# A change to a kernel

A Trainium2 kernel in raw Bass for eight cores. Each change is traced through the code before it is run; then its result is given, and at the end why.

## The reference

~~~python
import jax, jax.numpy as jnp
from jax import lax
import numpy as np
D_MODEL = 1024
BATCH = 8
SEQ = 4096
DEPTH = 2
N_EVEN = (DEPTH + 1) // 2
N_ODD = DEPTH // 2
EPS = 1e-6
A_WIDTH = D_MODEL // 2
CONV_WIDTH = 3
B_WIDTH = D_MODEL // 2
HG_HEADS = 4
HG_DK = B_WIDTH // HG_HEADS
HG_DV = B_WIDTH // HG_HEADS
HG_CHUNK = 64
IN0_SIZES = (A_WIDTH, A_WIDTH, A_WIDTH, B_WIDTH, B_WIDTH, B_WIDTH, B_WIDTH)
IN0_COLS = sum(IN0_SIZES)
IN0_SPLITS = tuple(int(s) for s in np.cumsum(IN0_SIZES)[:-1])
GM_WIDTH = D_MODEL
GM_GROUPS = 4
GM_CHUNK = 128
D_FF = 4 * D_MODEL
kernel_name = "hybrid_conv_hgrn2_gmlp_adaln"
def rmsnorm(x, g):
    xf = x.astype(jnp.float32)
    inv = lax.rsqrt(jnp.mean(xf * xf, axis=-1, keepdims=True) + EPS)
    return (xf * inv).astype(x.dtype) * g
def layernorm(x, g, b):
    xf = x.astype(jnp.float32)
    mu = jnp.mean(xf, axis=-1, keepdims=True)
    xc = xf - mu
    inv = lax.rsqrt(jnp.mean(xc * xc, axis=-1, keepdims=True) + EPS)
    return (xc * inv).astype(x.dtype) * g + b
def ada_modulation(c, w, b):
    m = jnp.einsum('bd,de->be', jax.nn.silu(c), w) + b
    return jnp.split(m[:, None, :], 6, axis=-1)
def short_conv_mixer(gate_b, gate_c, h, w_conv, b_conv):
    z = gate_c * h
    s = z.shape[1]
    zp = jnp.pad(z, ((0, 0), (CONV_WIDTH - 1, 0), (0, 0)))
    conv = b_conv
    for tap in range(CONV_WIDTH):
        conv = conv + zp[:, tap:tap + s, :] * w_conv[tap]
    return gate_b * conv
def hgrn2_mixer(q, f_logit, i, g, lower_bound, gain):
    f32 = jnp.float32
    bsz, s, _ = q.shape
    n_chunks = s // HG_CHUNK
    lb = lower_bound.astype(f32)
    f = lb + (1.0 - lb) * jax.nn.sigmoid(f_logit.astype(f32))
    log_f = jnp.log(f)
    k = 1.0 - f
    def to_chunks(t, d):
        return t.reshape(bsz, n_chunks, HG_CHUNK, HG_HEADS, d).transpose(1, 0, 3, 2, 4)
    qc = to_chunks(q.astype(f32), HG_DK)
    kc = to_chunks(k, HG_DK)
    lfc = to_chunks(log_f, HG_DK)
    vc = to_chunks(i.astype(f32), HG_DV)
    causal = jnp.tril(jnp.ones((HG_CHUNK, HG_CHUNK), dtype=bool))[:, :, None]
    def step(state, inp):
        qb, kb, lfb, vb = inp
        cum = jnp.cumsum(lfb, axis=2)
        o_inter = jnp.einsum('bhck,bhkv->bhcv', qb * jnp.exp(cum), state)
        diff = cum[:, :, :, None, :] - cum[:, :, None, :, :]
        decay = jnp.exp(jnp.where(causal, diff, -jnp.inf))
        scores = jnp.einsum('bhtk,bhtsk,bhsk->bhts', qb, decay, kb)
        o_intra = jnp.einsum('bhts,bhsv->bhtv', scores, vb)
        last = cum[:, :, -1:, :]
        k_dec = kb * jnp.exp(last - cum)
        new_state = (jnp.exp(last[:, :, 0, :])[..., None] * state
                     + jnp.einsum('bhck,bhcv->bhkv', k_dec, vb))
        return new_state, o_inter + o_intra
    s0 = jnp.zeros((bsz, HG_HEADS, HG_DK, HG_DV), f32)
    _, o = lax.scan(step, s0, (qc, kc, lfc, vc))
    o = o.transpose(1, 0, 3, 2, 4).reshape(bsz, s, HG_HEADS, HG_DV)
    o = o * lax.rsqrt(jnp.mean(o * o, axis=-1, keepdims=True) + EPS)
    o = o.reshape(bsz, s, HG_HEADS * HG_DV) * gain.astype(f32) * jax.nn.silu(g.astype(f32))
    return o.astype(q.dtype)
def spatial_gating_mixer(z, ln_g, ln_b, w_s, b_s):
    u, v = jnp.split(z, 2, axis=-1)
    v = layernorm(v, ln_g, ln_b)
    bsz, s, e = v.shape
    vc = v.reshape(bsz, s // GM_CHUNK, GM_CHUNK, GM_GROUPS, e // GM_GROUPS)
    mask = jnp.tril(jnp.ones((GM_CHUNK, GM_CHUNK), dtype=w_s.dtype))
    w = w_s * mask
    mixed = jnp.einsum('gts,bnsgd->bntgd', w, vc) + b_s.T[None, None, :, :, None]
    return u * mixed.reshape(bsz, s, e)
def setup_inputs(seed: int = 0) -> dict:
    key = jax.random.key(seed)
    ks = jax.random.split(key, 24)
    nrm = jax.random.normal
    D = D_MODEL
    inp = {}
    inp["x"] = nrm(ks[0], (BATCH, SEQ, D), jnp.float32)
    inp["c"] = nrm(ks[1], (BATCH, D), jnp.float32)
    inp["ada_w"] = nrm(ks[2], (DEPTH, D, 6 * D), jnp.float32) * D ** -0.5
    inp["ada_b"] = nrm(ks[3], (DEPTH, 6 * D), jnp.float32) * 0.02
    inp["norm_mix_g"] = 1.0 + 0.02 * nrm(ks[4], (DEPTH, D), jnp.float32)
    inp["norm_ffn_g"] = 1.0 + 0.02 * nrm(ks[5], (DEPTH, D), jnp.float32)
    inp["w_in0"] = nrm(ks[6], (N_EVEN, D, IN0_COLS), jnp.float32) * D ** -0.5
    inp["conv_w"] = nrm(ks[7], (N_EVEN, CONV_WIDTH, A_WIDTH), jnp.float32) * CONV_WIDTH ** -0.5
    inp["conv_b"] = 0.02 * nrm(ks[8], (N_EVEN, A_WIDTH), jnp.float32)
    inp["hg_lb"] = 0.5 * nrm(ks[9], (DEPTH + 1, B_WIDTH), jnp.float32)
    inp["hg_gain"] = 1.0 + 0.02 * nrm(ks[10], (N_EVEN, B_WIDTH), jnp.float32)
    inp["w_out0"] = nrm(ks[11], (N_EVEN, A_WIDTH + B_WIDTH, D), jnp.float32) * (A_WIDTH + B_WIDTH) ** -0.5
    inp["w_in1"] = nrm(ks[12], (N_ODD, D, 2 * GM_WIDTH), jnp.float32) * D ** -0.5
    inp["b_in1"] = 0.02 * nrm(ks[13], (N_ODD, 2 * GM_WIDTH), jnp.float32)
    inp["gm_ln_g"] = 1.0 + 0.02 * nrm(ks[14], (N_ODD, GM_WIDTH), jnp.float32)
    inp["gm_ln_b"] = 0.02 * nrm(ks[15], (N_ODD, GM_WIDTH), jnp.float32)
    inp["gm_ws"] = nrm(ks[16], (N_ODD, GM_GROUPS, GM_CHUNK, GM_CHUNK), jnp.float32) * GM_CHUNK ** -0.5
    inp["gm_bs"] = 1.0 + 0.02 * nrm(ks[17], (N_ODD, GM_GROUPS, GM_CHUNK), jnp.float32)
    inp["w_out1"] = nrm(ks[18], (N_ODD, GM_WIDTH, D), jnp.float32) * GM_WIDTH ** -0.5
    inp["w_ff1"] = nrm(ks[19], (DEPTH, D, D_FF), jnp.float32) * D ** -0.5
    inp["w_ff2"] = nrm(ks[20], (DEPTH, D_FF, D), jnp.float32) * D_FF ** -0.5
    inp["final_g"] = 1.0 + 0.02 * nrm(ks[21], (D,), jnp.float32)
    return inp
def reference(x, c, ada_w, ada_b, norm_mix_g, norm_ffn_g, w_in0, conv_w, conv_b,
              hg_lb, hg_gain, w_out0, w_in1, b_in1, gm_ln_g, gm_ln_b, gm_ws, gm_bs,
              w_out1, w_ff1, w_ff2, final_g):
    lower_bounds = jnp.cumsum(jax.nn.softmax(hg_lb.astype(jnp.float32), axis=0), axis=0)
    for layer in range(DEPTH):
        sh1, sc1, g1, sh2, sc2, g2 = ada_modulation(c, ada_w[layer], ada_b[layer])
        h = rmsnorm(x, norm_mix_g[layer]) * (1.0 + sc1) + sh1
        j = layer // 2
        if layer % 2 == 0:
            p = jnp.einsum('bsd,de->bse', h, w_in0[j])
            a_b, a_c, a_h, b_q, b_f, b_i, b_g = jnp.split(p, IN0_SPLITS, axis=-1)
            y_a = short_conv_mixer(a_b, a_c, a_h, conv_w[j], conv_b[j])
            y_b = hgrn2_mixer(b_q, b_f, b_i, b_g, lower_bounds[layer], hg_gain[j])
            y = jnp.einsum('bse,ed->bsd', jnp.concatenate([y_a, y_b], axis=-1), w_out0[j])
        else:
            z = jax.nn.gelu(jnp.einsum('bsd,de->bse', h, w_in1[j]) + b_in1[j])
            y = spatial_gating_mixer(z, gm_ln_g[j], gm_ln_b[j], gm_ws[j], gm_bs[j])
            y = jnp.einsum('bse,ed->bsd', y, w_out1[j])
        x = x + g1 * y
        h = rmsnorm(x, norm_ffn_g[layer]) * (1.0 + sc2) + sh2
        hid = jnp.square(jax.nn.relu(jnp.einsum('bsd,df->bsf', h, w_ff1[layer])))
        x = x + g2 * jnp.einsum('bsf,fd->bsd', hid, w_ff2[layer])
    return rmsnorm(x, final_g)
~~~

## The kernel

This version passes the check below. Parts that the changes do not touch are left out, as marked.

~~~python
import contextlib
import numpy as np
import concourse.bass as bass
import concourse.mybir as mybir
from concourse.bass_utils import run_bass_kernel_spmd
F32 = mybir.dt.float32
BF16 = mybir.dt.bfloat16
AF = mybir.ActivationFunctionType
ALU = mybir.AluOpType
D = 1024
S = 4096
TT = 512
NT = S // TT
# ... lines 14 to 26 left out
V_LNB = 192
# ... lines 28 to 58 left out
        self.last = None
# ... lines 60 to 64 left out
class Prog:
# ... lines 66 to 77 left out
    def dsem(self):
        n = len(self.dsems)
        if n == len(self.handles):
            self.handles.append(self.stack.enter_context(self.nc.semaphore("d%d" % n)))
        d = DSem(self.handles[n], n)
        self.dsems.append(d)
# ... lines 84 to 101 left out
    def op(self, q, fn, reads=(), writes=(), cost=0.1, dsem=None, table=None, nbytes=0, after=()):
# ... lines 103 to 106 left out
        for b in reads:
            assert b.w is not None or b.lo < 0, b.name
            if b.w is not None:
                preds.add(b.w)
            for x in b.over:
                if x.w is not None:
                    preds.add(x.w)
        for b in writes:
            if b.w is not None:
                preds.add(b.w)
            preds.update(b.r)
            for x in b.over:
                if x.w is not None:
                    preds.add(x.w)
                preds.update(x.r)
        if dsem is not None:
            if dsem.last is not None:
                preds.add(dsem.last)
            dsem.last = o.i
# ... lines 126 to 133 left out
        for b in reads:
            if b.w != o.i:
                b.r.append(o.i)
# ... lines 137 to 142 left out
        o.take = []
        o.holds = set(b.hold for b in list(reads) + list(writes) if b.hold is not None)
        for n in sorted(o.holds):
            if not self.banks[n].users:
                o.take.append(n)
            self.banks[n].users.append(o.i)
        for p in o.preds:
            self.ops[p].succs.append(o.i)
        self.ops.append(o)
# ... lines 152 to 154 left out
    def schedule(self):
# ... lines 156 to 168 left out
        for o in ops:
            if o.npred == 0:
                future[o.q].append((0.0, o.key, o.i))
        left = len(ops)
        while left:
            best = None
            for q in ENGINES:
                if avail[q]:
                    t = free[q]
                elif future[q]:
# ... lines 179 to 209 left out
            if q == "act" and o.table is not None and o.table != table:
                table = o.table
                order[q].append(("table", table))
# ... lines 213 to 222 left out
            for n in o.holds:
                busers[n] -= 1
                b = where[n]
                blast[b].append(o.i)
# ... lines 227 to 229 left out
            order[q].append(("op", o))
            glob.append(o)
            left -= 1
            for s_ in o.succs:
                x = ops[s_]
                x.npred -= 1
                if x.npred == 0:
# ... lines 237 to 242 left out
                    future[x.q].append((r, x.key, x.i))
# ... lines 244 to 246 left out
    def place_waits(self, glob, order):
# ... lines 248 to 252 left out
        for n, o in enumerate(glob):
# ... lines 254 to 256 left out
            for p in sorted(o.preds, key=lambda p: -pos[p]):
# ... lines 258 to 263 left out
                w.append((s, v))
# ... lines 265 to 278 left out
        for q in ENGINES:
            lst = []
            for kind, x in order[q]:
                if kind == "table":
                    lst.append(("t", x))
# ... lines 284 to 287 left out
                for s, v in best.items():
                    lst.append(("w", self.handle(s), v))
                if x.dsem is None:
                    lst.append(("o", x.fn, self.sem[q], 1))
                else:
                    lst.append(("o", x.fn, x.dsem.h, 16))
            self.q[q] = lst
        for q in ENGINES:
            if count[q]:
                self.q["sp"].append(("w", self.sem[q], count[q]))
        for d in self.dsems:
            if d.count:
                self.q["sp"].append(("w", d.h, d.count))
    def handle(self, s):
        return self.sem[s[1]] if s[0] == "q" else self.dsems[s[1]].h
    def emit(self, qn, eng):
        for th in self.q[qn]:
            if th[0] == "w":
                eng.wait_ge(th[1], th[2])
            elif th[0] == "t":
# ... lines 308 to 310 left out
SLOT = 8192
AR = 51680 * 4
KB = 1024
def build_program(ntiles=NT):
# ... lines 315 to 330 left out
    with contextlib.ExitStack() as stack:
        sems = {q: stack.enter_context(nc.semaphore("q_" + q)) for q in ENGINES}
        sb = lambda name, shape, dtype: stack.enter_context(nc.sbuf_tensor("sb_" + name, shape, dtype))
# ... lines 334 to 336 left out
        onesD = sb("onesD", [128, 128], BF16)
# ... lines 338 to 345 left out
        ps = stack.enter_context(nc.psum_tensor("ps", [128, 8, 512], F32))
# ... lines 347 to 350 left out
        def record(P):
# ... lines 352 to 355 left out
            b_consts, b_vcol, b_small, b_sil, b_lb = Buf("consts"), Buf("vcol"), Buf("small"), Buf("sil"), Buf("lb")
            b_mod = [[Buf("mod%d_%d" % (l, g)) for g in range(6)] for l in range(2)]
            b_s1 = [[Buf("s1_%d_%d" % (l, w)) for w in range(2)] for l in range(2)]
            xsb = [[Buf("xs%d_%d" % (t, c)) for c in range(8)] for t in range(NT)]
            def view(off, shape, dtype):
# ... lines 361 to 364 left out
                assert off % 4 == 0 and off + sz <= AR, (off, sz)
                v = arena[0:shape[0], off // 4:(off + sz + 3) // 4]
# ... lines 367 to 371 left out
                elif len(shape) == 4:
                    v = v.rearrange("p (a b c) -> p a b c", b=shape[2], c=shape[3])
                return v, sz
            class Region:
                def __init__(self, start, end=AR):
                    self.o = int(start)
                    self.end = int(end)
                def take(self, name, shape, dtype, nbuf=1):
                    v, sz = view(self.o, shape, dtype)
                    sz = (sz + 31) // 32 * 32
                    per = sz // nbuf
                    bufs = [P.buf("%s%d" % (name, i), self.o + i * per, per) for i in range(nbuf)]
                    self.o += sz
                    assert self.o <= self.end, (name, self.o, self.end)
                    return v, bufs
            def mm(e, out, lhsT, rhs, start, stop, skip=False):
                return e.matmul(out, lhsT, rhs, start=start, stop=stop, skip_group_check=skip)
            def act(out, in_, func, reads, writes, cost=0.6, table=None, bias=None, scale=1.0):
                if bias is None:
                    f = lambda e: e.activation(out=out, in_=in_, func=func, scale=scale)
                else:
                    f = lambda e: e.activation(out=out, in_=in_, func=func, bias=bias, scale=scale)
                return P.op("act", f, reads, writes, cost, table=table)
            def tt(out, in0, in1, op, reads, writes, cost=0.68, q="dve"):
                return P.op(q, lambda e: e.tensor_tensor(out=out, in0=in0, in1=in1, op=op), reads, writes, cost)
            def stt(out, in0, scalar, in1, op0, op1, reads, writes, cost=0.75):
                return P.op("dve", lambda e: e.scalar_tensor_tensor(out=out, in0=in0, scalar=scalar, in1=in1, op0=op0,
                                                                    op1=op1), reads, writes, cost)
# ... lines 400 to 405 left out
            def dma(q, out, in_, reads, writes, ds, nbytes, after=()):
                return P.op(q, lambda e: e.dma_start(out=out, in_=in_), reads, writes, 0.4, dsem=ds, nbytes=nbytes,
                            after=after)
# ... lines 409 to 412 left out
            def group8(bk, lhs, rhs, reads, n=8, start=True, stop=True, cost=1.73):
                pairs = [(lhs(k), rhs(k)) for k in range(n)]
                def f(e):
                    ins = None
                    for k, (a, b) in enumerate(pairs):
                        ins = mm(e, ps[:, bk, :], a, b, start and k == 0, stop and k == n - 1)
                    return ins
                return P.op("pe", f, reads, [bank[bk]], cost)
# ... lines 421 to 425 left out
            def vc(base, i):
                return vcol[:, base + i:base + i + 1]
            wslot = [P.buf("wslot%d" % k, k * SLOT, SLOT) for k in range(16)]
            wds = [P.dsem() for _ in range(16)]
            wlast = []
            def pool_dma(out, in_, reads, writes, ds, nbytes):
                o = dma("pool", out, in_, reads, writes, ds, nbytes, after=[wlast[-4]] if len(wlast) >= 4 else [])
                wlast.append(o)
# ... lines 434 to 444 left out
            RS = Region(196 * 1024)
# ... lines 446 to 448 left out
            P.op("dve", lambda e: e.tensor_copy(out=identb[:], in_=ident), [b_consts], [b_small], 0.2)
            memset(epsc[:], EPS, [b_small])
            memset(onesD[:], 1.0 / D, [b_small])
            memset(ones128[:], 1.0 / 128, [b_small])
            for t in range(2):
                bk = next_main()
                P.op("pe", lambda e, t=t, bk=bk: e.transpose(out=ps[:, bk, 0:128], in_=vrow[:, t, :], identity=ident),
                     [b_vrow, b_consts], [bank[bk]], 0.3)
                P.op("dve", lambda e, t=t, bk=bk: e.tensor_copy(out=vcol[:, t * 128:(t + 1) * 128], in_=ps[:, bk, 0:128]),
                     [bank[bk]], [b_vcol], 0.3)
            act(siluc[:], vcol[:, V_C:V_C + 8], AF.Silu, [b_vcol], [b_sil], 0.25, T_SILU)
            act(etmp[:, 0:12], vcol[:, V_HGLB:V_HGLB + 12], AF.Exp, [b_vcol], [b_lb], 0.25, T_EXP)
            tt(etmp[:, 12:16], etmp[:, 0:4], etmp[:, 4:8], ALU.add, [b_lb], [b_lb], 0.1)
            tt(etmp[:, 12:16], etmp[:, 12:16], etmp[:, 8:12], ALU.add, [b_lb], [b_lb], 0.1)
            P.op("dve", lambda e: e.reciprocal(out=etmp[:, 12:16], in_=etmp[:, 12:16]), [b_lb], [b_lb], 0.1)
            tt(lbc[:, 0:4], etmp[:, 0:4], etmp[:, 12:16], ALU.mult, [b_lb], [b_lb], 0.1)
            ts(lbc[:, 4:8], lbc[:, 0:4], -0.5, 0.5, ALU.mult, ALU.add, [b_lb], [b_lb], 0.1)
            ts(lbc[:, 8:12], lbc[:, 0:4], 0.5, 0.5, ALU.mult, ALU.add, [b_lb], [b_lb], 0.1)
# ... lines 467 to 470 left out
            def ada_piece(l, pc, ap, b, ds):
# ... lines 472 to 474 left out
                def f(e):
                    ins = None
                    for es in range(2):
                        for kc in range(8):
                            ins = mm(e, ps[:, bk, es:es + 1], ap[:, kc, es * 128:(es + 1) * 128], siluc[:, kc:kc + 1],
# ... lines 480 to 484 left out
                tt(modc[:, col:col + 2], ps[:, bk, 0:2], vcol[:, V_ADAB + col:V_ADAB + col + 2], ALU.add,
                   [bank[bk], b_vcol], [b_mod[l][grp]], 0.15)
                if pc % 4 == 3 and grp in (1, 4):
# ... lines 488 to 490 left out
                    stt(s1c[:, o:o + 8], modc[:, l * 48 + grp * 8:l * 48 + grp * 8 + 8], 1.0, vcol[:, base:base + 8],
                        ALU.add, ALU.mult, [b_mod[l][grp], b_vcol], [b_s1[l][w]], 0.15)
            RM = Region(72 * KB, 144 * KB)
# ... lines 494 to 511 left out
            RM = Region(144 * KB, 160 * KB)
# ... lines 513 to 515 left out
            RM = Region(160 * KB, 176 * KB)
            xr, xrb = RM.take("xr", [128, 8, TT], F32, 8)
            RM = Region(176 * KB)
# ... lines 519 to 521 left out
            RM = Region(186.25 * KB)
# ... lines 523 to 533 left out
            xls = [P.dsem() for _ in range(8)]
            xss = [P.dsem() for _ in range(8)]
            nx = {}
            def x_load(ring, src, sbufs, c, t):
# ... lines 538 to 541 left out
                dma("sp", xr[:, s, :], src[c, :, t * TT:(t + 1) * TT], sbufs, [xrb[s]], xls[s], 1 << 18)
                return s
            def norm_a(t, src, sb_of, xr, xrb, sq, sqb, bk=None):
                for c in range(8):
                    s = x_load((xr, xrb, 0), src, sb_of(t, c), c, t)
                    act(sq[:, c, :], xr[:, s, :], AF.Square, [xrb[s]], [sqb[c]])
                if bk is None:
                    bk = next_main()
                group8(bk, lambda k: onesD[:], lambda k: sq[:, k, :], [b_small] + sqb)
                return bk
            def norm_inv(bk, invB, b_inv):
                act(invB, ps[:, bk, :], AF.Ln, [bank[bk], b_small], [b_inv], 0.7, T_EXP, epsc[:, 0:1])
                act(invB, invB, AF.Exp, [b_inv], [b_inv], 0.6, T_EXP, scale=-0.5)
            def norm_b(l, which, t, src, sb_of, xr, xrb, h, hb, invB, b_inv, tmp, tmpb):
                sh = 0 if which == 0 else 3
                for c in range(8):
                    s = x_load((xr, xrb, 0), src, sb_of(t, c), c, t)
                    tb = c % 2
                    tt(tmp[:, tb, :], xr[:, s, :], invB, ALU.mult, [xrb[s], b_inv], [tmpb[tb]])
                    act(h[:, c, :], tmp[:, tb, :], AF.Identity, [tmpb[tb], b_mod[l][sh], b_s1[l][which]], [hb[c]], 0.75,
                        bias=mod(l, sh, c), scale=scol(l, which, c))
            def norm(l, which, t, src, sb_of, xr, xrb, h, hb, invB, b_inv, tmp, tmpb):
                norm_inv(norm_a(t, src, sb_of, xr, xrb, h, hb), invB, b_inv)
                norm_b(l, which, t, src, sb_of, xr, xrb, h, hb, invB, b_inv, tmp, tmpb)
            def m0_norm(t):
                p = t % 2
                norm(0, 0, t, x_d, lambda t, c: [], xr, xrb, hTs[p], hTbs[p],
                     invB, b_inv, tmp, tmpb)
            WV, WF, WQ, WG, WC, WH, WB, WO0, WO1 = range(9)
            win = {k: slot_view(k, "k") for k in range(9)}
            def m0_proj(t, slot, j, after=()):
# ... lines 573 to 575 left out
                group8(bk, lambda k: w[:, k, j * 128:(j + 1) * 128], lambda k: hTs[p][:, k, :],
                       [wslot[slot]] + hTbs[p] + list(after))
                return bk
            def m0_v(t, g):
                p = t % 2
                bk = next_main()
                w = win[WV]
                group8(bk, lambda k: hTs[p][:, k, g * 128:(g + 1) * 128], lambda k: w[:, k, :],
                       [wslot[WV]] + hTbs[p])
                act(vts[p][:, g, :], ps[:, bk, :], AF.Copy, [bank[bk]], [vtbs[p][g]])
            def m0_f(t, j):
                s = (j % 2) * 5
                bk = m0_proj(t, WF, j)
                act(G[:, s, :], ps[:, bk, :], AF.Tanh, [bank[bk]], [Gb[s]], table=T_SILU, scale=0.5)
            def m0_g(t, j):
                bk = m0_proj(t, WG, j)
                act(sg[:, j, :], ps[:, bk, :], AF.Silu, [bank[bk]], [sgb[j]], table=T_SILU)
            def c8(ap, t=64):
                return ap.rearrange("p (c t) -> p c t", t=t)
            def m0_gates(t, j):
# ... lines 596 to 604 left out
                ts(a2, a0, -1.0, 1.0, ALU.mult, ALU.add, [b0], [b2])
                P.op("dve", lambda e: e.tensor_tensor_scan(out=a3, data0=cmask, data1=a1, initial=0.0, op0=ALU.mult,
                                                           op1=ALU.add), [b1, b_consts], [b3], 1.22)
# ... lines 608 to 611 left out
                tt(v16(a0), v16(a3), v16(a3)[:, :, 31:32].to_broadcast([128, 16, 32]), ALU.subtract, [b3], [b0])
                act(a0, a0, AF.Exp, [b0], [b0], table=T_EXP, scale=-1.0)
                v4 = lambda ap: ap.rearrange("p (c h t) -> p h c t", h=2, t=32)
                tt(el[:, u, :], c8(a4)[:, :, 31], c8(a4)[:, :, 63], ALU.mult, [b4], [elb[u]], 0.1)
                tt(KO(0), v4(a2), v4(a1), ALU.mult, [b2, b1], [Kb[u]])
                tt(KO(512), v4(a2), v4(a0), ALU.mult, [b2, b0], [Kb[u]])
                tt(KS0, KD0, c8(a4)[:, :, 63:64].to_broadcast([128, 8, 32]), ALU.mult,
                   [Kb[u], b4], [Kb[u]], 0.4)
                bk = m0_proj(t, WQ, j, [b3])
                stt(Q[:, 2 * u, :], ps[:, bk, :], la(j), a4, ALU.mult, ALU.mult, [bank[bk], b4, b_lb], [Qb[2 * u]])
                tt(c8(Q[:, 2 * u + 1, :])[:, :, 0:32], c8(Q[:, 2 * u, :])[:, :, 32:64],
                   c8(a4)[:, :, 31:32].to_broadcast([128, 8, 32]), ALU.mult, [Qb[2 * u], b4], [Qb[2 * u + 1]], 0.4)
            def m0_unit(t, j):
# ... lines 625 to 629 left out
                psT = ps[:, BT, :].bitcast(BF16)
# ... lines 631 to 636 left out
                P.op("pe", fT, [Kb[u], b_small], [bank[BT]], 0.4)
                act(kdT[:, u, :], psT[:, 0:512], AF.Copy, [bank[BT]], [kdTb[u]])
                BSC = next_main()
                def fS(e):
                    ins = None
                    for g in range(4):
                        for I in range(2):
                            lhs = Kf[:, u * 1568 + I * 512 + g * 128:u * 1568 + I * 512 + g * 128 + 128]
                            rhs = Q4[:, 0, 2 * g:2 * g + 2, I * 32:I * 32 + 32]
                            out = ps[:, BSC, g * 128:(g + 1) * 128].rearrange("p (c t) -> p c t", t=64)[:, :, I * 32:I * 32 + 32]
                            ins = mm(e, out, lhs, rhs, True, True)
                    return ins
                P.op("pe", fS, [Kb[u], Qb[2 * u]], [bank[BSC]], 0.8)
                tt(scT[:, u, :].rearrange("p (g t) -> p g t", t=128), ps[:, BSC, :].rearrange("p (g t) -> p g t", t=128),
                   maskbd.unsqueeze(1).to_broadcast([128, 4, 128]), ALU.mult, [bank[BSC], b_consts], [scTb[u]])
                BU = [next_main(), next_main()]
                def fU(e):
                    ins = None
                    for half in range(2):
                        r0 = half * 64
                        for g in range(4):
                            ins = mm(e, ps[:, BU[half], g * 128:(g + 1) * 128], kdT[r0:r0 + 64, u, g * 128:(g + 1) * 128],
# ... lines 659 to 662 left out
                def fI(e):
                    ins = None
                    for g in range(4):
                        ins = mm(e, ps[:, BO, g * 128:(g + 1) * 128], vts[p][:, g, j * 128:(j + 1) * 128],
# ... lines 667 to 670 left out
                for c in range(8):
# ... lines 672 to 674 left out
                    stt(dst, src, el[:, u, c:c + 1], ps[:, bk, (c // 2) * 128:(c // 2) * 128 + 128], ALU.mult, ALU.add,
# ... lines 676 to 682 left out
                for part in range(2):
                    def fX(e, part=part):
                        ins = None
                        for c in range(part * 4, part * 4 + 4):
                            ins = mm(e, ps[:, BO, c * 64:(c + 1) * 64].rearrange("p (a t) -> p a t", t=32),
# ... lines 688 to 690 left out
                act(osq, ps[:, BO, :], AF.Square, [bank[BO]], [osqb])
                BZ = next_main()
                P.op("pe", lambda e: mm(e, ps[:, BZ, :], ones128[:], osq, True, True), [osqb, b_small], [bank[BZ]], 0.25)
                act(invo, ps[:, BZ, :], AF.Ln, [bank[BZ], b_small], [invob], 0.7, T_EXP, epsc[:, 0:1])
                act(invo, invo, AF.Exp, [invob], [invob], 0.6, T_EXP, scale=-0.5)
                stt(t1, ps[:, BO, :], vc(V_GAIN, j), sg[:, j, :], ALU.mult, ALU.mult, [bank[BO], osqb, sgb[j], b_vcol], [t1b])
                tt(ycB[:, j, :], t1, invo, ALU.mult, [t1b, invob], [ycBb[j]])
            def m0_conv(t, j):
                p = t % 2
                r = j % 2
                bk = m0_proj(t, WC, j)
                act(acv[:, r, :], ps[:, bk, :], AF.Copy, [bank[bk]], [acvb[r]])
                bk = m0_proj(t, WH, j, [acvb[r]])
                act(zz[:, r, 0:2], hal[:, j, 0:2], AF.Copy, [halb[j]], [zzb[r]], 0.22)
                tt(zz[:, r, 2:TT + 2], ps[:, bk, :], acv[:, r, :], ALU.mult, [bank[bk], acvb[r]], [zzb[r]])
                act(acc[:, r, :], zz[:, r, 2:TT + 2], AF.Identity, [zzb[r], b_vcol], [accb[r]], 0.75, bias=vc(V_CONVB, j),
                    scale=vc(V_CONVW, 8 + j))
                act(hal[:, j, 0:2], zz[:, r, TT:TT + 2], AF.Copy, [zzb[r]], [halb[j]], 0.22)
                for tap in (1, 0):
                    stt(acc[:, r, :], zz[:, r, tap:tap + TT], vc(V_CONVW, tap * 4 + j), acc[:, r, :], ALU.mult, ALU.add,
                        [zzb[r], accb[r], b_vcol], [accb[r]])
                bk = m0_proj(t, WB, j, [zzb[r]])
                tt(ycAs[p][:, j, :], ps[:, bk, :], acc[:, r, :], ALU.mult, [bank[bk], accb[r]], [ycAbs[p][j]])
            def m0_out(t):
                p = t % 2
                for c in range(8):
                    s = x_load((xr, xrb, 4), x_d, [], c, t)
                    bk = next_main()
                    w = win[WO0 + c // 4]
                    group8(bk, lambda k: w[:, k, (c % 4) * 128:(c % 4) * 128 + 128],
                           lambda k: ycAs[p][:, k, :] if k < 4 else ycB[:, k - 4, :],
                           [wslot[WO0 + c // 4]] + ycAbs[p] + ycBb)
                    stt(xr[:, s, :], ps[:, bk, :], mod(0, 2, c), xr[:, s, :], ALU.mult, ALU.add,
# ... lines 724 to 726 left out
                v, _ = view(n * 4096, [128, 8, 256], BF16)
                b = P.buf("ada0_%d" % n, n * 4096, 4096)
                ada_piece(0, n, v, b, P.dsem())
            xst = []
            for t in range(2):
                xv, xvb = Region(G0 if t == 0 else 7 * SLOT).take("x0_%d" % t, [128, 8, TT], F32, 8)
# ... lines 733 to 739 stand in the diff
            memset(Sc[:], 0.0, Scb)
            memset(Kf, 0.0, Kb)
            for t in range(2):
                xv, xvb = xst[t]
                h, hb = hTs[t], hTbs[t]
                for c in range(8):
                    act(h[:, c, :], xv[:, c, :], AF.Square, [xvb[c]], [hb[c]])
                bk = next_main()
                group8(bk, lambda k: onesD[:], lambda k: h[:, k, :], [b_small] + hb)
                norm_inv(bk, invB, b_inv)
                for c in range(8):
                    tt(xv[:, c, :], xv[:, c, :], invB, ALU.mult, [xvb[c], b_inv], [xvb[c]])
# ... lines 752 to 763 stand in the diff
                load_w(WO0 + k, "k", wo0v[:, :, k * 512:(k + 1) * 512])
            def m0_pair(t, j):
                for i in (j, j + 1):
                    m0_f(t, i)
                for i in (j, j + 1):
                    m0_g(t, i)
            def m0_step_ada(t, k):
# ... lines 771 to 776 stand in the diff
                v1 = wff1_d[l].rearrange("(kc p) e -> p kc e", p=128)
                v2 = wff2_d[l].rearrange("(fc p) d -> p fc d", p=128)
                ho, xo = (144, 128) if final else (128, 144)
                hid, hidb = Region(ho * KB).take("hid%d" % l, [128, 16, TT], BF16, 16)
                xa0, xab0 = Region(xo * KB).take("fx0%d" % l, [128, 8, TT], F32, 8)
                R = Region(160 * KB)
# ... lines 783 to 795 stand in the diff
                    ads = [P.dsem(), P.dsem()]
                lsem = [[P.dsem() for _ in range(4)] for _ in range(2)]
                ssem = [[P.dsem() for _ in range(4)] for _ in range(2)]
                def load(t):
                    xa, xab = xas[t % 2], xabs[t % 2]
                    for q in range(4):
                        dma("sp", xa[:, 2 * q:2 * q + 2, :],
                            xs_d[2 * q:2 * q + 2, :, t * TT:(t + 1) * TT].rearrange("c p t -> p c t"),
                            xsb[t][2 * q:2 * q + 2], xab[2 * q:2 * q + 2], lsem[t % 2][q], 1 << 19)
# ... lines 805 to 813 stand in the diff
                        tb = c % len(tmb)
                        tt(tm[:, tb, :], xa[:, c, :], inv, ALU.mult, [xab[c], invb_], [tmb[tb]])
                        act(h[:, c, :], tm[:, tb, :], AF.Identity, [tmb[tb], b_mod[l][3], b_s1[l][1]], [hb[c]], 0.75,
                            bias=mod(l, 3, c), scale=scol(l, 1, c))
                def ff1(t, half):
                    for fl in range(16):
# ... lines 820 to 822 left out
                        group8(bk, lambda k: w[:, k, (fc % 4) * 128:(fc % 4) * 128 + 128], lambda k: h[:, k, :],
                               [wslot[m1s[fc // 4]]] + hb)
                        r = fl % 2
                        act(rt[:, r, :], ps[:, bk, :], AF.Relu, [bank[bk]], [rtb[r]])
                        tt(hid[:, fl, :], rt[:, r, :], rt[:, r, :], ALU.mult, [rtb[r]], [hidb[fl]], 0.43)
                def ff2(t, half):
                    xa, xab = xas[t % 2], xabs[t % 2]
                    for c in range(8):
                        bk = next_main()
                        for part in range(2):
                            def lhs(k, part=part):
                                fl = part * 8 + k
                                return w2[half * 4 + fl // 4][:, fl % 4, c * 128:(c + 1) * 128]
                            group8(bk, lhs, lambda k, part=part: hid[:, part * 8 + k, :],
                                   [wslot[m2s[half * 4 + part * 2 + i]] for i in range(2)] + hidb[part * 8:part * 8 + 8],
                                   start=part == 0, stop=part == 1)
# ... lines 839 to 845 stand in the diff
                        dma("sp", dst[2 * q:2 * q + 2, :, t * TT:(t + 1) * TT].rearrange("c p t -> p c t"),
                            xa[:, 2 * q:2 * q + 2, :], xab[2 * q:2 * q + 2], bufs[2 * q:2 * q + 2],
                            ssem[t % 2][q], 1 << 19)
# ... lines 849 to 855 stand in the diff
                        stt(xa[:, c, :], xa[:, c, :], vc(V_FING, c), fiv, ALU.mult, ALU.mult,
                            [xab[c], fivb, b_vcol], [xab[c]])
                    store(t, out_d, [Buf("o") for _ in range(8)])
                def pre():
                    P.key_shift = -300
                    load(0)
                    norm_f(0)
                    P.key_shift = 0
                def run(hook):
# ... lines 865 to 869 left out
                    for t in range(NT):
# ... lines 871 to 873 left out
                        if t + 1 < NT:
# ... lines 875 to 878 left out
                        if t + 1 < NT:
                            norm_f(t + 1)
                        if t == NT - 1 and hook is not None:
                            hook()
                        ff2(t, 1)
                        if final:
                            final_norm(t)
                        else:
                            store(t, xs_d, xsb[t])
                return pre, run
            def m1():
# ... lines 890 to 899 stand in the diff
                uT, ub = R.take("u", [128, 8, TT], BF16, 8)
                ym, ymb = R.take("ym", [128, 8, TT], BF16, 8)
                R = Region(128 * KB)
                gv, gvb = R.take("gv", [128, 8, 512], F32, 8)
                xr, xrb = R.take("m1x", [128, 8, TT], F32, 8)
                h1, hb1 = R.take("m1h1", [128, 8, TT], BF16, 8)
                t1, t1b = R.take("m1t", [128, 2, TT], F32, 2)
                R = Region(176 * KB)
                h0, hb0 = R.take("m1h0", [128, 8, TT], BF16, 8)
                hs, hbs = [h0, h1], [hb0, hb1]
                wmT, (wmb,) = R.take("wmT", [128, 4, 128], BF16)
                onb, (onbb,) = R.take("onb", [128, 128], BF16)
                st6, st6b = R.take("st6", [128, 4, 16], F32, 4)
                mv, (mvb,) = R.take("mv", [128, 4, 2], F32)
                rs, (rsb,) = R.take("rs", [128, 4], F32)
                nb, (nbb,) = R.take("nb", [128, 4], F32)
                R = Region(186.25 * KB)
                invB, (b_inv,) = R.take("m1inv", [128, TT], F32)
                tmp, tmpb = R.take("m1tmp", [128, 2, TT], F32, 2)
                bvB, (bvb,) = R.take("bvB", [128, D], F32)
                gp, gpb = R.take("gp", [128, 2, 512], F32, 2)
                xb = lambda t, c: [xsb[t][c]]
                nbk = {}
                def n1a(t):
                    nbk[t] = norm_a(t, xs_d, xb, xr, xrb, sq, sqb)
                def n1i(t):
# ... lines 926 to 931 stand in the diff
                    bk = next_main()
                    w = wi[2 + hh]
                    group8(bk, lambda k: h[:, k, g * 128:(g + 1) * 128], lambda k: w[:, k, :], [wslot[hh]] + hb)
                    tt(gp[:, hh, :], ps[:, bk, :], bvB[:, hh * 512:(hh + 1) * 512], ALU.add, [bank[bk], bvb], [gpb[hh]])
                    act(gv[:, k, :], gp[:, hh, :], AF.Gelu_apprx_tanh, [gpb[hh]], [gvb[k]], table=T_GELU)
                    P.op("dve", lambda e: e.bn_stats(out=st6[:, g, hh * 6:hh * 6 + 6], in_=gv[:, k, :]),
# ... lines 938 to 940 left out
                def v_rs():
                    act(rs, mv[:, :, 1], AF.Ln, [mvb, b_small], [rsb], 0.25, T_EXP, epsc[:, 0:1])
                    act(rs, rs, AF.Exp, [rsb], [rsb], 0.25, T_EXP, scale=-0.5)
                    stt(nb, mv[:, :, 0], -1.0, rs, ALU.mult, ALU.mult, [mvb, rsb], [nbb], 0.1)
                def v_ln():
                    for g in range(4):
# ... lines 947 to 950 left out
                        else:
                            ts(vn[:, g, :], gg, rs[:, g:g + 1], nb[:, g:g + 1], ALU.mult, ALU.add, rd, [vnb[g]], 0.8)
                def u_mm(t, ec):
                    h, hb = hs[t % 2], hbs[t % 2]
                    bk = next_main()
                    w = wi[ec // 4]
                    group8(bk, lambda k: w[:, k, (ec % 4) * 128:(ec % 4) * 128 + 128], lambda k: h[:, k, :],
                           [wslot[2 + ec // 4]] + hb)
                    act(uT[:, ec, :], ps[:, bk, :], AF.Gelu_apprx_tanh, [bank[bk], b_vcol], [ub[ec]], 0.69, T_GELU,
                        vc(V_BIN1U, ec))
                def c_mm(ec):
                    bk = next_main()
                    def f(e):
                        ins = None
                        for g in range(4):
                            ins = mm(e, ps[:, bk, g * 128:(g + 1) * 128], vn[:, g, ec * 128:(ec + 1) * 128],
                                     wmT[:, ec // 2, :], True, True)
                        return ins
                    P.op("pe", f, vnb + [wmb], [bank[bk]], 0.4)
                    r = ec % 2
                    stt(t1[:, r, :].rearrange("p (g t) -> p g t", t=128),
                        ps[:, bk, :].rearrange("p (g t) -> p g t", t=128), vc(V_LNG, ec),
                        RB[:, ec, :].unsqueeze(1).to_broadcast([128, 4, 128]), ALU.mult, ALU.add,
                        [bank[bk], b_vcol, RBb[ec]], [t1b[r]])
                    tt(ym[:, ec, :], t1[:, r, :], uT[:, ec, :], ALU.mult, [t1b[r], ub[ec]], [ymb[ec]])
                def o_part(t):
                    for c in range(8):
# ... lines 978 to 980 left out
                        group8(bk, lambda k: w[:, k, (c % 4) * 128:(c % 4) * 128 + 128], lambda k: ym[:, k, :],
                               [wslot[4 + c // 4]] + ymb)
                        stt(xr[:, s, :], ps[:, bk, :], mod(l, 2, c), xr[:, s, :], ALU.mult, ALU.add,
                            [bank[bk], xrb[s], b_mod[l][2]], [xrb[s]])
                        dma("sp", xs_d[c, :, t * TT:(t + 1) * TT], xr[:, s, :], [xrb[s]], [xsb[t][c]], xss[s], 1 << 18)
                def pre():
# ... lines 987 to 989 left out
                    dma("sp", bsB, rows_d[0:1, R_BS:R_BS + 512].partition_broadcast(128), [], [bsb], d2, 1 << 18)
                    dma("sp", ws, gmws_d.rearrange("g t s -> t g s"), [], [wsb], d3, 1 << 18)
                    tt(ws, ws, tril.unsqueeze(1).to_broadcast([128, 4, 128]), ALU.mult, [wsb, b_consts], [wsb])
                    memset(onb, 1.0, [onbb])
                    bk0 = next_main()
                    def f(e):
                        ins = None
                        for g in range(4):
                            ins = e.transpose(out=ps[:, bk0, g * 128:(g + 1) * 128], in_=ws[:, g, :], identity=ident)
                        return ins
                    P.op("pe", f, [wsb, b_consts], [bank[bk0]], 0.8)
                    act(wmT, ps[:, bk0, :].rearrange("p (g t) -> p g t", t=128), AF.Copy, [bank[bk0]], [wmb])
# ... lines 1002 to 1016 stand in the diff
                        load_w(4 + i, "k", wo1v[:, :, i * 512:(i + 1) * 512])
                    for k in range(8):
                        v_mm(0, k)
                    n1a(1)
                    v_rs()
                    n1i(1)
                    v_ln()
                    n1b(1)
                    for t in range(NT):
                        for k in range(8):
                            u_mm(t, k)
                            c_mm(k)
                            if t + 1 < NT:
                                v_mm(t + 1, k)
                            if k == 2 and t + 2 < NT:
                                n1a(t + 2)
                        if t + 1 < NT:
                            v_rs()
                            if t + 2 < NT:
                                n1i(t + 2)
                            v_ln()
                        if t + 2 < NT:
                            n1b(t + 2)
                        if t == NT - 1:
# ... lines 1041 to 1085 stand in the diff
            f0_run(m1_pre)
            m1_run()
            f1[1](None)
        handles, assign = [], None
        for _ in range(2):
            P = Prog(nc, stack, sems, handles, assign)
            record(P)
# ... lines 1093 to 1123 left out
def make_vecs(b, c, ada_b, norm_mix_g, norm_ffn_g, conv_w, conv_b, hg_lb, hg_gain, b_in1, final_g, gm_ln_g, gm_ln_b):
# ... lines 1125 to 1137 left out
    v[V_LNB:V_LNB + 8] = gm_ln_b[0].reshape(8, 128)
    return v
def make_in_maps(x, c, ada_w, ada_b, norm_mix_g, norm_ffn_g, w_in0, conv_w, conv_b, hg_lb, hg_gain, w_out0,
# ... lines 1141 to 1151 left out
    for b in range(NCORES):
# ... lines 1153 to 1156 left out
        maps.append(m)
# ... lines 1158 to 1166 left out
~~~

## The check

Each version is built for the chip and then run in the instruction-level simulator with its race detector on. The run must end, and the outputs must be finite and agree with the reference within bounds. A version can fail by a data race, a semaphore race, a deadlock, NaN or inf, wrong values, a read of memory that it has not written, or a refusal by the build. The simulator fills memory that was never written with NaN and refuses most reads of bytes that still belong to an earlier tile. The race detector takes semaphore waits and drains, with what follows from them, as order. Queue order serves between TensorE's matmuls and transposes, except in the row-tile case below; on another engine it does not order a compute instruction's write after an earlier compute instruction's read, whatever the distance. It also counts as data races, when nothing orders them, two engines on one PSUM bank and 32-partition quadrant, reads included; two matmuls from different row tiles of one tiling mode into one bank and quadrant; and two Pool instructions in which different Q7 cores both read or both write the same 16 partitions, the cores being counted from each operand's start partition. A wait on an engine's compute instruction covers its earlier compute instructions. Most reads of SBUF or PSUM bytes last written under another tensor's name are refused, padding included.

## Change 1, to the kernel above

~~~diff
--- before.py
+++ after.py
@@ -733,7 +733,7 @@
                 xst.append((xv, xvb))
                 for q in range(4):
                     dma("sp", xv[:, 2 * q:2 * q + 2, :], x_d[2 * q:2 * q + 2, :, t * TT:(t + 1) * TT].rearrange("c p t -> p c t"),
-                        [], xvb[2 * q:2 * q + 2], xls[t * 4 + q], 1 << 19)
+                        [], xvb[2 * q:2 * q + 2], xls[t * 4 + q], 1 << 19, after=wlast[-1:] if t else ())
             for k, ch in ((WV, 5), (WC, 1), (WH, 2), (WB, 0), (WF, 4), (WG, 6), (WQ, 3)):
                 load_w(k, "k", w0v[:, :, ch * 512:(ch + 1) * 512])
             memset(hal[:], 0.0, halb)
@@ -752,12 +752,10 @@
                     act(h[:, c, :], xv[:, c, :], AF.Identity, [xvb[c], b_mod[0][0], b_s1[0][0]], [hb[c]], 0.75,
                         bias=mod(0, 0, c), scale=scol(0, 0, c))
             m0_ada = [8, 9, 10, 11] + list(range(12, 24))
-            for t in range(2):
-                for g in range(4):
-                    m0_v(t, g)
-            for t in range(2):
-                for j in range(4):
-                    m0_conv(t, j)
+            for g in range(4):
+                m0_v(0, g)
+            for j in range(4):
+                m0_conv(0, j)
             for n in m0_ada[:4]:
                 ada_piece(0, n, ad1, ad1b, ad1s)
             for k in range(2):
@@ -771,6 +769,18 @@
                 if t < 6:
                     for n in m0_ada[4 + 2 * t + k:5 + 2 * t + k]:
                         ada_piece(0, n, ad1, ad1b, ad1s)
+            def sq_bufs(off, name):
+                a, ab = Region(off).take(name, [128, 3, TT], F32, 3)
+                b, bb = Region(off + 6144).take(name + "b", [128, TT], BF16)
+                return [a[:, 0, :], a[:, 1, :], a[:, 2, :], b], ab + bb
+            def sum_sq(x, xb, c, q, qb):
+                if c == 0:
+                    act(q[2], x, AF.Square, [xb], [qb[2]])
+                    return
+                i = c % 2
+                act(q[i], x, AF.Square, [xb], [qb[i]])
+                o = 3 if c == 7 else 2
+                tt(q[o], q[i], q[2], ALU.add, [qb[i], qb[2]], [qb[o]])
             def ffn(l, final, m1s, m2s):
                 w1 = [slot_view(k, "k") for k in m1s]
                 w2 = [slot_view(k, "w") for k in m2s]
@@ -783,13 +793,14 @@
                 xa1, xab1 = R.take("fx1%d" % l, [128, 8, TT], F32, 8)
                 xas, xabs = [xa0, xa1], [xab0, xab1]
                 h, hb = R.take("fh%d" % l, [128, 8, TT], BF16, 8)
+                hq, hqb = sq_bufs(176 * KB, "fhq%d" % l)
                 rt, rtb = R.take("frt%d" % l, [128, 2, TT], BF16, 2)
                 R = Region(186.25 * KB)
                 inv, (invb_,) = R.take("finv%d" % l, [128, TT], F32)
                 if final:
                     tm, tmb = R.take("ftm%d" % l, [128, 1, TT], F32, 1)
                     fiv, (fivb,) = R.take("ffiv%d" % l, [128, TT], F32)
-                    fsq, fsqb = R.take("fsq%d" % l, [128, 8, TT], BF16, 8)
+                    fq, fqb = sq_bufs(R.o, "fsq%d" % l)
                 else:
                     tm, tmb = R.take("ftm%d" % l, [128, 2, TT], F32, 2)
                     adr = [R.take("fad%d_%d" % (l, i), [128, 8, 256], BF16) for i in range(2)]
@@ -805,9 +816,9 @@
                 def norm_f(t):
                     xa, xab = xas[t % 2], xabs[t % 2]
                     for c in range(8):
-                        act(h[:, c, :], xa[:, c, :], AF.Square, [xab[c]], [hb[c]])
+                        sum_sq(xa[:, c, :], xab[c], c, hq, hqb)
                     bk = next_main()
-                    group8(bk, lambda k: onesD[:], lambda k: h[:, k, :], [b_small] + hb)
+                    P.op("pe", lambda e: mm(e, ps[:, bk, :], onesD[:], hq[3], True, True), [b_small, hqb[3]], [bank[bk]], 0.25)
                     act(inv, ps[:, bk, :], AF.Ln, [bank[bk], b_small], [invb_], 0.7, T_EXP, epsc[:, 0:1])
                     act(inv, inv, AF.Exp, [invb_], [invb_], 0.6, T_EXP, scale=-0.5)
                     for c in range(8):
@@ -839,7 +850,7 @@
                         stt(xa[:, c, :], ps[:, bk, :], mod(l, 5, c), xa[:, c, :], ALU.mult, ALU.add,
                             [bank[bk], xab[c], b_mod[l][5]], [xab[c]])
                         if final and half == 1:
-                            act(fsq[:, c, :], xa[:, c, :], AF.Square, [xab[c]], [fsqb[c]])
+                            sum_sq(xa[:, c, :], xab[c], c, fq, fqb)
                 def store(t, dst, bufs):
                     xa, xab = xas[t % 2], xabs[t % 2]
                     for q in range(4):
@@ -849,7 +860,7 @@
                 def final_norm(t):
                     xa, xab = xas[t % 2], xabs[t % 2]
                     bk = next_main()
-                    group8(bk, lambda k: onesD[:], lambda k: fsq[:, k, :], [b_small] + fsqb)
+                    P.op("pe", lambda e: mm(e, ps[:, bk, :], onesD[:], fq[3], True, True), [b_small, fqb[3]], [bank[bk]], 0.25)
                     act(fiv, ps[:, bk, :], AF.Ln, [bank[bk], b_small], [fivb], 0.7, T_EXP, epsc[:, 0:1])
                     act(fiv, fiv, AF.Exp, [fivb], [fivb], 0.6, T_EXP, scale=-0.5)
                     for c in range(8):
@@ -890,10 +901,10 @@
                 l = 1
                 wi = [slot_view((k + 2) % 4, "k") for k in range(4)]
                 wo = [slot_view(4 + k, "k") for k in range(2)]
-                R = Region(80 * KB, 88 * KB)
-                RB, RBb = R.take("RB", [128, 8, 128], F32, 8)
-                bsB, (bsb,) = R.take("bsB", [128, 512], F32)
+                bsB, (bsb,) = Region(196.25 * KB).take("bsB", [128, 512], F32)
+                R = Region(88 * KB, 96 * KB)
                 ws, (wsb,) = R.take("ws", [128, 4, 128], F32)
+                RB, RBb = Region(120 * KB).take("RB", [128, 8, 128], F32, 8)
                 R = Region(88 * KB, 128 * KB)
                 sq, sqb = R.take("m1sq", [128, 8, TT], BF16, 8)
                 vn, vnb = R.take("vn", [128, 4, D], BF16, 4)
@@ -926,6 +937,7 @@
                     norm_inv(nbk[t], invB, b_inv)
                 def n1b(t):
                     norm_b(1, 0, t, xs_d, xb, xr, xrb, hs[t % 2], hbs[t % 2], invB, b_inv, tmp, tmpb)
+                rbk = []
                 def v_mm(t, k):
                     h, hb = hs[t % 2], hbs[t % 2]
                     g, hh = k // 2, k % 2
@@ -1002,15 +1014,17 @@
                     bk1 = next_main()
                     P.op("pe", lambda e: mm(e, ps[:, bk1, :], onb, wmT.rearrange("p g t -> p (g t)"), True, True),
                          [onbb, wmb], [bank[bk1]], 0.25)
-                    for ec in range(8):
-                        g = ec // 2
-                        stt(RB[:, ec, :], ps[:, bk1, g * 128:(g + 1) * 128], vc(V_LNB, ec), bsB[:, g * 128:(g + 1) * 128],
-                            ALU.mult, ALU.add, [bank[bk1], b_vcol, bsb], [RBb[ec]], 0.35)
+                    rbk.append(bk1)
                     n1a(0)
                     n1i(0)
                     n1b(0)
                     P.key_shift = 0
                 def run():
+                    bk1 = rbk[0]
+                    for ec in range(8):
+                        g = ec // 2
+                        stt(RB[:, ec, :], ps[:, bk1, g * 128:(g + 1) * 128], vc(V_LNB, ec), bsB[:, g * 128:(g + 1) * 128],
+                            ALU.mult, ALU.add, [bank[bk1], b_vcol, bsb], [RBb[ec]], 0.35)
                     for i in (2, 3, 0, 1):
                         load_w((i + 2) % 4, "k", w1v[:, :, i * 512:(i + 1) * 512])
                     for i in range(2):
@@ -1041,45 +1055,41 @@
                             f1[0]()
                         o_part(t)
                 return pre, run
-            f1 = ffn(1, True, [6, 7, 8, 9, 2, 3, 11, 12], [0, 1, 10, 13, 4, 5, 14, 15])
+            f1 = ffn(1, True, [6, 7, 8, 9, 3, 11, 12, 13], [10, 0, 1, 2, 14, 4, 5, 15])
             m0_pair(0, 0)
             m0_gates(0, 0)
+            conv_next = [4]
+            def m0_conv_upto(n):
+                while conv_next[0] < min(n, 4 * NT):
+                    m0_conv(conv_next[0] // 4, conv_next[0] % 4)
+                    conv_next[0] += 1
+            AHEAD = 3
             for t in range(NT):
                 last = t == NT - 1
+                if 2 <= t + 1 < NT:
+                    m0_norm(t + 1)
                 m0_gates(t, 1)
                 m0_unit(t, 0)
-                if t >= 2:
-                    m0_conv(t, 0)
-                if 2 <= t + 1 < NT:
-                    m0_norm(t + 1)
+                m0_conv_upto(4 * t + 1 + AHEAD)
                 m0_pair(t, 2)
                 m0_gates(t, 2)
-                if last:
-                    m0_conv(t, 1)
                 m0_unit(t, 1)
-                if last:
-                    m0_conv(t, 2)
-                elif t >= 2:
-                    m0_conv(t, 1)
+                m0_conv_upto(4 * t + 2 + AHEAD)
                 m0_step_ada(t, 0)
                 m0_gates(t, 3)
-                if last:
-                    m0_conv(t, 3)
                 m0_unit(t, 2)
-                if t >= 2 and not last:
-                    m0_conv(t, 2)
+                m0_conv_upto(4 * t + 3 + AHEAD)
                 if t + 1 < NT:
                     m0_pair(t + 1, 0)
                     m0_gates(t + 1, 0)
                 m0_unit(t, 3)
-                if t >= 2 and not last:
-                    m0_conv(t, 3)
+                m0_conv_upto(4 * t + 4 + AHEAD)
                 m0_step_ada(t, 1)
-                if 2 <= t + 1 < NT:
+                if t + 1 < NT:
                     for g in range(4):
                         m0_v(t + 1, g)
                 if last:
-                    f0_pre, f0_run = ffn(0, False, [WV, WF, WG, WQ, WO0, WO1, 10, 11], [WC, WH, WB, 9, 12, 13, 14, 15])
+                    f0_pre, f0_run = ffn(0, False, [WC, WH, WB, WV, WO0, WO1, 10, 11], [WF, WG, WQ, 9, 12, 13, 14, 15])
                     f0_pre()
                 m0_out(t)
             m1_pre, m1_run = m1()
~~~

### Trace

1. The hunks, in the diff's order:
   - The start-up loads of x tile 1 gain `after=wlast[-1:]`.
   - Up front, `m0_v` and `m0_conv` run for tile 0 only.
   - `sq_bufs` and `sum_sq` are new: three F32 [128,512] buffers and one BF16.
   - `ffn` gets `hq` at 176 KB and `fq` at `R.o`. Its two norms use one matmul on buffer 3.
   - In `m1`, `bsB` moves to 196.25 KB, `ws` to 88 KB and `RB` to 120 KB. The `RB` ops move from `pre` to `run`, with the bank carried in `rbk`.
   - The slot lists of f1 and f0 are permuted.
   - The m0 loop gets `m0_conv_upto`, an earlier `m0_norm`, and `m0_v(t + 1)` for every t.

2. The `after` argument. `pool_dma` passes `[wlast[-4]]`, so a list of entries of `wlast` is the accepted form, and `wlast[-1:]` is such a list or empty. The awaited DMA was recorded earlier, so no cycle arises. The semaphores `xls[t * 4 + q]` keep indices 0 to 7. Closed.

3. The convolutions, by hand. `conv_next` starts at 4.
   - At t=0 the limits are 4, 5, 6 and 7, so (1,0), (1,1) and (1,2) are recorded.
   - At t=1 the limits are 8 to 11, so (1,3), (2,0), (2,1) and (2,2) are recorded.
   - At t=7 the first limit is 32, which gives (7,3); `min(n, 4 * NT)` stops the rest.
   - Each (t,j) occurs once and each j keeps its order through `hal`.
   - Does any one run before its input? (1,*) reads `hTs[1]`, filled by the start-up loop over two tiles. (2,0) at t=1 reads `hTs[0]`, and `m0_norm(2)` is now recorded at the head of t=1. For a middle trip, t=4, (5,0) reads `hTs[1]`, which `m0_norm(5)` filled at the head of that trip. Closed.

4. Does the earlier `m0_norm(t + 1)` destroy data still needed? It writes `hTs[(t+1)%2]`, which holds tile t-1. After trip t-1, convolutions up to (t,2), the gates, and `m0_v` of tile t-1 are recorded. Of tile t's convolutions only (t,3) is pending; it reads the other parity, as do the gates and pairs of tile t still pending. Write after read is held by `preds.update(b.r)`.

5. `ycAs` has two copies. (2,0), in trip 1, writes `ycAs[0]`, and `m0_out(0)`, its reader, was recorded at the end of trip 0. At the end of trip 1, `m0_out(1)` reads `ycAs[1]` complete with (1,3). At t=7 all four parts are recorded before `m0_out(7)`. Closed.

6. `m0_v(1, g)` is now recorded at the end of trip 0, after `m0_unit(0, 3)` and before `m0_unit(1, 0)`. It writes `vts[1]`, whose first reader is in trip 1. In a middle trip, `m0_v(5)` in trip 4 also writes `vts[1]`, and the units of tile 3 are all recorded. Closed.

7. `sum_sq` arithmetic. c=0 writes q2. c=1 writes q1 and q2=q1+q2. c=2 uses q0. c=7 writes q3=q1+q2. All eight squares enter once. The running sum is F32 and is rounded once to BF16 before a BF16 matmul with 1/D. The rounding is small and averages over 128 partitions. Both operands of the Vector add are in SBUF at partition 0. The exact in-place F32 add has no shifted overlap. Reuse of q0 and q1 waits on the earlier add through `b.r`, which orders Scalar against Vector by semaphore. The next tile's c=0 square waits for the c=7 reader of q2. Closed.

8. `hq` spans 176 to 182 KB for F32 and 182 to 183 KB for BF16. `h` is 176 to 184 KB, so `hq[3]` shares bytes with `h[6]`. Could `h[6]` be written before the matmul reads `hq[3]`? The matmul declares `hqb[3]` as a read, and the write of `hb[6]` takes `preds.update(x.r)` for each overlapping buffer. It also follows `inv`, which follows that matmul. In the other direction, the squares of the next tile wait for the readers of `hb`. The registration of `over` is in omitted lines; the existing arena sharing uses the same `P.buf`. `rt` begins at 184 KB, clear of `hq`.

9. `fq` starts at 186.25+2+2+2=192.25 KB and takes 7 KB, to 199.25 KB. AR is 206720 bytes, 201.875 KB. It fits, and the old `fsq` reached 200.25 KB. `fq[3]` is written at c=7 of `ff2(t,1)` and read in `final_norm(t)`. Closed.

10. m1 placement.
    - `ws` is 88 to 90 KB, in slot 11, which is in f0's m1 list. The hook comes before `ff2(t, 1)`, whose slots are 12 to 15. The order of `ff1(t,1)` is in omitted lines, but the old `RB` and `ws` lay in slots 10 and 11, likewise m1 slots. `n1a(0)` overwrites `ws` through `sq` only after the transpose has read it.
    - `bsB` is 196.25 to 198.25 KB. It overlaps the second `adr` buffer of f0 and `gp[0]`. `gp[0]` is first written in `v_mm(0, 0)`, recorded after the `RB` ops in `run`.
    - `adr` uses lie in omitted lines. Whether one follows the hook is not printed.

11. `RB` is 120 to 124 KB, in slot 15. Slot 15 is f0's `m2s[7]`, read in `ff2(7, 1)`. That is recorded before `m1_run()`, so the write waits on those matmuls. `ym` ends at 120 KB. The last reader is `c_mm(7)` of t=7, and f1's load into slot 15 waits for it if recorded in f1's `run`, whose first lines are omitted; `pre` prints only `load(0)` and `norm_f(0)`.

12. Bank `bk1` now lives from `pre` to `run`. Could another group take it? `users.append` includes the eight `RB` ops, and `busers[n] -= 1` counts them down, so the hold lasts. Looking up `bank[bk]` long after `next_main()` is already exercised by `nbk[t]` between `n1a(t + 2)` and `n1i`. PE and Vector on this bank are ordered by RAW.

13. Can the hold stall the scheduler? `RB` needs `ff2(7,1)`, whose groups need a bank each, one after another. `v_mm(0, 0)` may hold a bank while `gp[0]` waits for `RB`. The remaining banks serve `ff2`, which is recorded earlier and ready once `hid` is. All banks filling with `v_mm` and `u_mm` groups first would need PE to pass over ready earlier work. The selection code is omitted, so some doubt remains.

14. Slot lists. f0 has 4,5,6,0,7,8,10,11 and 1,3,2,9,12,13,14,15. f1 has 6,7,8,9,3,11,12,13 and 10,0,1,2,14,4,5,15. Each covers 0 to 15 once. `w1` and `wslot[m1s[...]]` come from the same list, as do those of m2. In m1, `wi[2+hh]` is slot hh and `wi[ec//4]` is slot 2+ec//4, matching the declared reads.

15. Closures. `bk` in `norm_f` and `final_norm` is not rebound before the lambda runs. `rbk` and `conv_next` are created anew in each `record`. Closed.

16. Weighing. No printed line breaks an order, a size or a value. The riskiest new access is `RB` in slot 15 with its long-held bank. It is closed by recording the `RB` ops in `run`, after `ff2(7, 1)`, and by the user count on the bank. The remaining doubt is in the omitted scheduler. The forecast is a pass.

Verdict before the run: it passes the check (chance of passing: 87 in 100).

### Result

The version passed the check. It also gave the right result on a Trainium2 chip.

## Why change 1 passed

A near version gave wrong values:

~~~text
output 0 (8, 4096, 1024): relative error 9.903e-01 (under 2e-2 is asked for); farthest at (3, 3259, 684): -12.814404487609863 for 1.206462025642395
~~~

From that version to this one:

~~~diff
--- before.py
+++ after.py
@@ -902,6 +902,6 @@
                 wi = [slot_view((k + 2) % 4, "k") for k in range(4)]
                 wo = [slot_view(4 + k, "k") for k in range(2)]
+                bsB, (bsb,) = Region(196.25 * KB).take("bsB", [128, 512], F32)
                 R = Region(88 * KB, 96 * KB)
-                bsB, (bsb,) = R.take("bsB", [128, 512], F32)
                 ws, (wsb,) = R.take("ws", [128, 4, 128], F32)
                 RB, RBb = Region(120 * KB).take("RB", [128, 8, 128], F32, 8)
~~~

The place where this could most easily break is `bsB`. It is loaded in `pre`, but its readers, the eight `RB` ops, now stand in `run`, after `n1a(0)`.

`n1a(0)` writes squares into `sq`, which covers 88 to 96 KB. The line that keeps the bias intact is `bsB, (bsb,) = Region(196.25 * KB).take("bsB", [128, 512], F32)`. At 196.25 to 198.25 KB it shares its bytes in `m1` only with `gp[0]`, first written in `v_mm(0, 0)`, after the `RB` ops.

The near version took `bsB` from `Region(88 * KB, 96 * KB)`, at 88 to 90 KB. There `sq[0]` and `sq[1]` overwrite it. By the printed code of `op`, the later read takes `x.w` of overlapping buffers, so it is ordered after the squares: no race, only wrong data. All views lie in one `arena`, so likely no other-tensor refusal applies. The `RB` ops then add pairs of BF16 squares, read as F32, in place of the bias, and the result is finite but wrong, with relative error 9.903e-01.

`ws`, at 88 to 90 KB, may stay under `sq`, because its transpose is recorded in `pre` before `n1a(0)`. The rule comes from the code: recorded dependencies order overlapping accesses and do not preserve a value that is read later. The near version on the chip: not run.

The trace in hindsight. The forecast was right. Step 10, with step 11, came nearest to deciding it: it put `bsB` at 196.25 to 198.25 KB and closed `gp[0]` by record order. It tested `sq` against `ws` but not against the lifetime of `bsB`, which moving the `RB` ops stretched past `n1a(0)`; step 16 named `RB` and its bank as the riskiest access instead.

Step 10 is false in "the old `RB` and ws lay in slots 10 and 11": they lay at 80 to 84 KB and 86 to 88 KB, both in slot 10.

Steps 8, 10, 11 and 13 left points on omitted lines: registration of `over`, `adr` use after the hook, the start of f1's `run`, and bank selection. The pass settles that none of them breaks this version.

To carry over. When a buffer's readers are moved later in a kernel whose views share one arena, list every overlapping buffer written between its load and the moved reads. Where each such overwrite covers only part of the buffer, as here, tracked dependencies will order it without a race report and still deliver the wrong data.
